# A change to a kernel

A Trainium2 kernel in raw Bass. Each change is traced through the code before it is run; then its result is given, and at the end why.

## The inputs

From the reference program:

~~~python
D_MODEL = 1024
BATCH = 1
SEQ = 256
DEPTH = 2
GRID_W = 64
CTX_LEN = 256
HEAD_DIM = 64
ATT_Q_HEADS = 8
ATT_KV_HEADS = 2
ATT_WINDOW = 128
ATT_BLOCK = 128
RET_HEADS = 4
RET_CHUNK = 128
RET_K_SCALE = HEAD_DIM ** -0.5
CONV_CH = 256
CONV_WIDTH = 31
ROPE_BASE = 10000.0
ROPE_FREQS = HEAD_DIM // 4
D_ATT = ATT_Q_HEADS * HEAD_DIM
D_RET = RET_HEADS * HEAD_DIM
D_MIX = D_ATT + D_RET + CONV_CH
ATT_KV_W = ATT_KV_HEADS * HEAD_DIM
C_ATT_K = 0
C_ATT_V = C_ATT_K + ATT_KV_W
C_RET_K = C_ATT_V + ATT_KV_W
C_RET_V = C_RET_K + D_RET
KV_COLS = C_RET_V + D_RET
C_ATT_Q = KV_COLS
C_RET_Q = C_ATT_Q + D_ATT
C_RET_G = C_RET_Q + D_RET
C_CONV = C_RET_G + D_RET
IN_COLS = C_CONV + 2 * CONV_CH
D_FF = 2816
N_EXPERTS = 8
TOP_K = 2
D_FF_EXPERT = 3584
N_DENSE = (DEPTH + 1) // 2
N_MOE = DEPTH // 2
EPS = 1e-6
NEG_INF = -1e30
kernel_name = 'hybrid_parallel_heads_dit_block'
~~~

The reference program's inputs, by name, type and shape:

~~~text
x: float32 [1, 256, 1024]
c: float32 [1, 1024]
ctx: float32 [1, 256, 1024]
c_ctx: float32 [1024]
ada_w: float32 [2, 1024, 6144]
ada_b: float32 [2, 6144]
norm1_w: float32 [2, 1024]
norm2_w: float32 [2, 1024]
w_in: float32 [2, 1024, 2304]
w_out: float32 [2, 1024, 1024]
q_norm_w: float32 [2, 64]
k_norm_w: float32 [2, 64]
attn_sink: float32 [2, 8]
ret_decay_f: float32 [2, 4]
ret_decay_b: float32 [2, 4]
ret_gn_w: float32 [2, 256]
conv_w: float32 [2, 31, 256]
conv_b: float32 [2, 256]
conv_ln_w: float32 [2, 256]
conv_ln_b: float32 [2, 256]
ffn_w_gate: float32 [1, 1024, 2816]
ffn_w_up: float32 [1, 1024, 2816]
ffn_w_down: float32 [1, 2816, 1024]
router_w: float32 [1, 1024, 8]
moe_w_gate: float32 [1, 8, 1024, 3584]
moe_w_up: float32 [1, 8, 1024, 3584]
moe_w_down: float32 [1, 8, 3584, 1024]
~~~

## The kernel

This version passes the check below. Parts that the changes do not touch are left out, as marked.

~~~python
from contextlib import ExitStack
import concourse.bass as bass
from concourse import mybir
ALU = mybir.AluOpType
ACT = mybir.ActivationFunctionType
AX = mybir.AxisListType
F32 = mybir.dt.float32
F32R = mybir.dt.float32r
I32 = mybir.dt.int32
P = 128
D_MODEL, SEQ, CTX_LEN, DEPTH = 1024, 256, 256, 2
HEAD_DIM, Q_HEADS, KV_HEADS, RET_HEADS = 64, 8, 2, 4
CONV_CH, CONV_WIDTH = 256, 31
D_FF, N_EXPERTS, D_FF_EXPERT = 2816, 8, 3584
GRID_W, ROPE_BASE, WINDOW = 64, 10000.0, 128
EPS = 1e-6
KT = D_MODEL // P
TT = SEQ // P
NT = 2 * TT
C_K, C_V, C_RK, C_RV, C_Q, C_RQ, C_RG, C_CONV, IN_COLS = 0, 128, 256, 512, 768, 1280, 1536, 1792, 2304
PCOLS = C_CONV
SLICE = 512
ITEM = KT * SLICE // 2
RAW = 4
PARTS = 4
FF_TILES = D_FF // P
EF_SLICES = D_FF_EXPERT // SLICE
PAIRS = N_EXPERTS // 2
PAIR_SLICES = 2 * EF_SLICES
# ... lines 30 to 35 stand in the diff
N_SMALL = 12
def shape_constants():
    import numpy as np
    part = np.arange(P)
# ... lines 40 to 59 left out
    tok = (np.arange(TT) * P)[None, :] + part[:, None]
    e = np.stack([np.stack([SEQ - 1 - tok, tok], -1), np.stack([tok + 1, SEQ - tok], -1)], 1)
# ... lines 62 to 71 stand in the diff
    at, places = 0, {}
    for name, a in out.items():
        places[name] = (at, a.shape[1])
        at += a.shape[1]
    return np.concatenate([a.astype(np.float32) for a in out.values()], axis=1), places
def build(nc, io, place):
    ctx = ExitStack()
    with ctx:
        def sb(name, shape, dt=F32):
            return ctx.enter_context(nc.sbuf_tensor(name, shape, dt))
        def sem(name):
            return ctx.enter_context(nc.semaphore(name))
        def phase(*tensors):
            guards = [nc.sbuf_tensor(name, [P, n], dt) for name, n, dt in tensors]
            handles = [g.__enter__() for g in guards]
            for g in reversed(guards):
                g.__exit__(None, None, None)
            return handles
# ... lines 90 to 92 left out
        ada = sb("ada", [P, 48, 2])
# ... lines 94 to 100 stand in the diff
        convw = sb("convw", [P, 2, CONV_WIDTH])
# ... lines 102 to 113 left out
        ssq = sb("ssq", [P, NT])
        rstd = sb("rstd", [P, NT])
# ... lines 116 to 127 left out
        lnt = sb("lnt", [P, 16])
# ... lines 129 to 133 left out
        bank = [ctx.enter_context(nc.psum_tensor(f"bank{i}", [P, 512], F32)) for i in range(8)]
        VB, AB, OB = bank[0:4], bank[4:7], bank[7]
        def table(name):
            a, n = place[name]
            return const[:, a:a + n]
        ident = table("identity")
        cos64 = table("cos").rearrange("p (t k) -> p t k", t=TT)
        sin64 = table("sin").rearrange("p (t a h f) -> p t a h f", t=TT, a=2, h=2)
# ... lines 142 to 149 stand in the diff
            ("gap_decay", (64 - 24 - 2) * KB - (4 * CBW + 8), F32), ("decay", 8 * KB, F32), ("SC", 8 * KB, F32), ("gb", 8 * KB, F32),
            ("PT", 4 * KB, F32), ("VW", 4 * KB, F32), ("hTr", 32 * KB, F32R), ("proj", 28 * KB, F32),
            ("QK", 10 * KB, F32), ("RO", 4 * KB, F32), ("ST", 2 * KB, F32), ("mask", 4 * KB, F32))
        _, heads_t, _, hTf_t, _, xn_t = phase(
            ("gap_heads", 96 * KB, F32), ("heads", 16 * KB, F32), ("gap_hTf", 16 * KB, F32), ("hTf", 16 * KB, F32),
            ("gap_xn", 12 * KB, F32), ("xn", 16 * KB, F32))
        _, SG_t, YG_t, _, HFr_t, HF_t = phase(
            ("gap_sg", 88 * KB, F32), ("SG", 4 * KB, F32), ("YG", 4 * KB, F32), ("gap_hfr", 32 * KB, F32),
            ("HFr", 44 * KB, F32R), ("HF", 4 * KB, F32))
        _, XEr_t, HTr_t, SA_t, ACC_t, PA_t, XF_t, HE_t, SCAT_t, _, SGE_t, GBX, YS = phase(
            ("gap_e", 96 * KB, F32), ("XEr", 16 * KB, F32R), ("HTr", 8 * KB, F32R), ("SA", 8 * KB, F32),
            ("ACC", 8 * KB, F32), ("PA", 9 * KB, F32), ("XF", 4 * KB, F32), ("HE", 4 * KB, F32),
            ("SCAT", 2 * KB, F32), ("gap_e2", 9 * KB, F32), ("SGE", 4 * KB, F32), ("GBX", 4 * KB, F32), ("YS", 4 * KB, F32))
# ... lines 163 to 169 stand in the diff
        dec = decay_t[:, :]
# ... lines 171 to 176 left out
        VW = VW_t[:, :].rearrange("p (t h d e) -> p t h d e", t=TT, h=RET_HEADS, d=2)
        hTr = hTr_t[:, :].rearrange("p (two k c) -> p two k c", two=2, k=KT)
        hTr_f = hTr_t[:, :].bitcast(F32).rearrange("p (two k c) -> p two k c", two=2, k=KT)
# ... lines 180 to 187 left out
        CV = AD_t[:, 0:1024].rearrange("p (t c) -> p t c", t=NT)
        hTf = hTf_t[:, :].rearrange("p (k c) -> p k c", k=KT)
        xn = xn_t[:, :].rearrange("p (t c) -> p t c", t=NT)
# ... lines 191 to 202 left out
        XF = XF_t[:, :].rearrange("p (k s) -> p k s", k=KT)
        WR = XF_t[:, :].rearrange("p (b i s) -> p b i s", b=2, i=4)
# ... lines 205 to 207 left out
        raw_loaded = [sem(f"raw_loaded{i}") for i in range(RAW)]
# ... lines 209 to 215 stand in the diff
        xe_high, xe_ready = sem("gathered_parts_high"), sem("gathered_parts_ready")
        ht_hi = sem("hidden_transposed_high")
        gate_half, up_half, down_half = sem("gate_half"), sem("up_half"), sem("down_half")
        v_full, v_done = sem("vector_bank_full"), sem("vector_bank_evacuated")
        a_full, a_done = sem("scalar_bank_full"), sem("scalar_bank_evacuated")
        tables_in, x_in, c_in = sem("tables_in"), sem("x_in"), sem("c_in")
        mask_in = sem("mask_in")
        small_in, bias_in, router_in = sem("small_in"), sem("bias_in"), sem("router_in")
        cond_ready = sem("cond_ready")
        mod_ready = sem("modulation_ready")
        sq_ready, rstd_ready, xn_ready = sem("squares_ready"), sem("rstd_ready"), sem("normalized_ready")
        x_ready = sem("residual_ready")
# ... lines 228 to 258 left out
            def after(s, n=1):
                seen[s] = seen.get(s, 0) + n
                eng.wait_ge(s, seen[s])
# ... lines 262 to 264 left out
            def step(ins):
                n[0] += 1
                ins.then_inc(s, 1)
                eng.wait_ge(s, n[0])
# ... lines 269 to 271 left out
        def cols(w, a, b, k0=0, k1=KT):
            return w[k0 * P:k1 * P, a:b].rearrange("(k p) n -> p k n", p=P)
        IN_SLICES = [(C_Q, C_RQ), (0, 384), (384, 768), (C_RQ, C_CONV), (C_CONV, IN_COLS)]
        HALVES = ((0, KT // 2), (KT // 2, KT))
# ... lines 276 to 289 stand in the diff
                for k0, k1 in HALVES:
                    items.append(([cols(io["w_in"][layer], a, b, k0, k1)], k1 - k0, b - a, n % 2, (n + layer) % 2))
# ... lines 292 to 298 left out
            if layer == 0:
                first["ffn"] = len(items)
                n = 0
# ... lines 302 to 315 stand in the diff
        for g in range(PAIR_SLICES):
# ... lines 317 to 327 left out
        last_use = {}
        job = {}
        @block.tensor
        def _(pe):
            after = counter(pe)
            n_v, n_a, n_i, n_u, n_norm = [0], [0], [0], [0], [0]
            def open_v(name=None):
                n = n_v[0]
                n_v[0] += 1
                if n >= len(VB):
                    pe.wait_ge(v_done, n - len(VB) + 1)
                if name:
                    job[name] = n
                return VB[n % len(VB)]
            def open_a(name=None):
                n = n_a[0]
                n_a[0] += 1
                if n >= len(AB):
                    pe.wait_ge(a_done, n - len(AB) + 1)
                if name:
                    job[name] = n
                return AB[n % len(AB)]
            def next_item():
                n = n_i[0]
                n_i[0] += 1
                _, k, width, _, s = items[n]
                pe.wait_ge(lo_ready, n + 1)
                hi, lo = (parts[:, s, i, 0:k * width].rearrange("p (k n) -> p k n", k=k) for i in range(2))
                return n, hi, lo
            def part_used(n, mm):
                n_u[0] += 1
                mm.then_inc(slot_used, 1)
                last_use[n] = (slot_used, n_u[0])
            def three(out, st, mv, start, stop):
# ... lines 362 to 413 stand in the diff
                                mm = three(outs[t][:, 0:b_ - a], (hTr[:, 0, k, tok], hTr[:, 1, k, tok]),
                                           (hi[:, k - k0, :], lo[:, k - k0, :]), k == 0, k == KT - 1)
                            if k1 == KT:
                                mm.then_inc(v_full if t % 2 == 0 else a_full, 1)
# ... lines 418 to 585 left out
            def dense_ffn():
                for p0 in range(0, FF_TILES, HALF_FF):
                    for f in range(p0, p0 + HALF_FF):
                        n, hi, lo = next_item()
                        for half in range(2):
# ... lines 591 to 607 stand in the diff
                                    tok = slice(t * P, (t + 1) * P)
                                    mm = three(outs[t][:, :], (HFr[:, 0, f, tok], HFr[:, 1, f, tok]),
                                               (hi[:, f - f0, :], lo[:, f - f0, :]), f == 0, f == HALF_FF - 1)
                                    if f == HALF_FF - 1:
                                        mm.then_inc(v_full, 1)
                            if f1 < HALF_FF:
# ... lines 614 to 619 stand in the diff
                pe.wait_ge(v_done, n_v[0] - 1)
# ... lines 621 to 629 left out
                nc.tensor.matmul(b[:, 0:8], table("before"), chosen[:, 0, :], start=True, stop=True)
                nc.tensor.matmul(b[:, 8:16], table("ones"), chosen[:, 0, :], start=True, stop=False)
                nc.tensor.matmul(b[:, 8:16], table("before"), chosen[:, 1, :], start=False, stop=True)
# ... lines 633 to 643 left out
            def experts(part):
                G, U, Y, T, M = bank[0], bank[1], bank[2:4], bank[4:6], bank[6:8]
# ... lines 646 to 725 left out
                scatter(PAIRS, -1)
# ... lines 727 to 736 stand in the diff
                states()
                retention(layer)
# ... lines 739 to 749 stand in the diff
            spread_gate(5, (0,))
# ... lines 751 to 757 left out
        def _(sp):
# ... lines 759 to 761 left out
            sp.dma_start(X[:, 0:TT, :], io["x"].rearrange("b (t p) n -> p (b t) n", p=P)).then_inc(x_in, 16)
            sp.dma_start(X[:, TT:NT, :], io["ctx"].rearrange("b (t p) n -> p (b t) n", p=P)).then_inc(x_in, 16)
            holder = [None] * RAW
# ... lines 765 to 771 stand in the diff
                part_w = width // len(srcs)
# ... lines 773 to 803 left out
        def _(act):
# ... lines 805 to 807 left out
            def take():
                n = n_a[0]
                n_a[0] += 1
                act.wait_ge(a_full, n + 1)
                return AB[n % len(AB)]
# ... lines 813 to 816 left out
            def split_to(stop):
                while n_hi[0] < stop:
                    n = n_hi[0]
                    n_hi[0] += 1
                    srcs, k, width, r, s = items[n]
                    loads[r] += len(srcs)
                    act.wait_ge(raw_loaded[r], 16 * loads[r])
                    if holders[s] is not None:
                        act.wait_ge(*last_use[holders[s]])
                    if n == first["ffn"] + 2:
                        act.wait_ge(v_full, job[("mixed", 0)])
# ... lines 828 to 833 stand in the diff
                act.dma_start(convwr[:, :], io["conv_w"][layer]).then_inc(small_in, 16)
                for dst, src in ((qkw[:, 0, :], "q_norm_w"), (qkw[:, 1, :], "k_norm_w"), (sink[:, :], "attn_sink"),
                                 (dlog[:, 0, :], "ret_decay_f"), (dlog[:, 1, :], "ret_decay_b"),
# ... lines 837 to 866 stand in the diff
            def gate_rows(rows, streams):
# ... lines 868 to 896 left out
            def experts(part):
                G, T, M = bank[0], bank[4:6], bank[6]
# ... lines 899 to 940 left out
            for layer in range(DEPTH):
                tiles = tiles_of(layer)
                nt = len(tiles)
                if layer == 0:
                    small_loads(0)
# ... lines 946 to 967 stand in the diff
                for s, (a, b_) in enumerate(IN_SLICES[:-1]):
# ... lines 969 to 991 left out
                for t in tiles:
                    for half in range(2):
                        n = job[("mix", layer, t, half)]
                        act.wait_ge(v_full, n + 1)
                        nc.scalar.activation(hTr[:, 0, 4 * half:4 * half + 4, t * P:(t + 1) * P],
                                             VB[n % len(VB)][:, :].rearrange("p (k n) -> p k n", k=4), ACT.Copy).then_inc(mix_hi, 1)
# ... lines 998 to 1008 stand in the diff
                        nc.scalar.activation(HFr[:, 0, f % HALF_FF, :], HF[:, f % 2, :], ACT.Copy).then_inc(ff_hi, 1)
                    for p0 in range(0, FF_TILES, HALF_FF):
                        for f in range(p0, p0 + HALF_FF):
                            b = take()
                            if f >= 2:
                                act.wait_ge(v_done, job[("up", f - 2)] + 1)
# ... lines 1015 to 1028 stand in the diff
            nc.scalar.activation(best[:, 3, :], best[:, 2, :], ACT.Exp).then_inc(lexp_out, 1)
            gate_rows(GBX[:, :].rearrange("p (s n) -> p s n", s=1), (0,))
# ... lines 1031 to 1038 left out
        def _(pool):
            after = counter(pool)
            step = stepper(pool, p_step)
# ... lines 1042 to 1054 stand in the diff
                    lo = 0 if t in tiles_of(layer) else 8
                    after(qss_ready)
                    rsqrt(qrs[:, t, lo:], qst[:, t, lo:], qss[:, t, lo:], 1.0 / HEAD_DIM).then_inc(qrs_ready, 1)
# ... lines 1058 to 1060 left out
                for t in range(TT):
                    val = proj[:, TT + t, C_RV:C_RV + 256].rearrange("p (h e) -> p h e", h=RET_HEADS)
                    for d in range(2):
                        ins = nc.gpsimd.tensor_tensor(VW[:, t, :, d, :], val,
                                                      dtok[:, 0, t, :, d].unsqueeze(2).broadcast_to([P, RET_HEADS, HEAD_DIM]),
                                                      ALU.mult)
                    ins.then_inc(vw_ready, 1)
                after(ro_var)
# ... lines 1069 to 1077 stand in the diff
            step = stepper(dve, v_step)
            n_v = [0]
            x_count = [0]
            n_lo = [0]
            def split_to(stop):
                while n_lo[0] < stop:
                    n = n_lo[0]
                    n_lo[0] += 1
                    _, k, width, r, s = items[n]
# ... lines 1087 to 1097 stand in the diff
                dve.wait_ge(v_full, n + 1)
                return VB[n % len(VB)]
            def emptied():
                dve.wait_ge(v_done, n_v[0])
            def tt(out, a, b, op):
                return nc.vector.tensor_tensor(out, a, b, op)
            def copy_out(out, src):
# ... lines 1105 to 1132 stand in the diff
                        k = 2 * kp + kk
# ... lines 1134 to 1139 stand in the diff
                for h in range(RET_HEADS):
                    ins = nc.vector.tensor_scalar(decay[:, h, :], ahead, dneg[:, h, 0:1], None, ALU.mult)
# ... lines 1142 to 1144 left out
                for h in range(RET_HEADS):
                    ins = tt(dtok[:, :, :, h, :].rearrange("p w t d -> p (w t) d"), expo,
# ... lines 1147 to 1323 left out
            def add_gated(half, t, last):
                s = t // TT
                y = YG[:, t % 2, :]
                x = X[:, t, half * 512:(half + 1) * 512]
                tt(y, take()[:, :], GB[:, s, half * 512:(half + 1) * 512], ALU.mult).then_inc(v_done, 1)
                emptied()
                ins = tt(x, x, y, ALU.add)
# ... lines 1331 to 1337 stand in the diff
                idx = table("experts").unsqueeze(1).broadcast_to([P, TT, N_EXPERTS])
# ... lines 1339 to 1391 left out
            def experts(part):
                U, Y, T, M = bank[1], bank[2:4], bank[4:6], bank[6:8]
# ... lines 1394 to 1457 left out
                with dve.Fori(1, PAIRS) as i:
# ... lines 1459 to 1485 stand in the diff
                attention(layer, att_base + NT)
                att_base += NT + 8 * len(tiles)
                conv_norm(layer)
                for t in tiles:
                    for half in range(2):
# ... lines 1491 to 1494 left out
                        tt(hTr[:, 1, k, tok], b[:, :].rearrange("p (k n) -> p k n", k=4), hTr_f[:, 0, k, tok], ALU.subtract)\
                            .then_inc(v_done, 1)
                O = first["out", layer]
# ... lines 1498 to 1511 stand in the diff
                        tt(HFr[:, 1, f % HALF_FF, :], HF[:, f % 2, :], HFr_f[:, 0, f % HALF_FF, :], ALU.subtract).then_inc(ff_lo, 1)
                    for p0 in range(0, FF_TILES, HALF_FF):
                        for f in range(p0, p0 + HALF_FF):
                            b = take()
                            dve.wait_ge(a_done, job[("gate", f)] + 1)
                            if f >= 2:
                                dve.wait_ge(ff_lo, f - 1)
# ... lines 1519 to 1534 stand in the diff
            place_tokens(0)
# ... lines 1536 to 1556 left out
    arrays, io = {}, {}
# ... lines 1558 to 1561 left out
        io[name] = nc.dram_tensor(f"in_{name}_dram", a.shape, _mybir.dt.from_np(a.dtype), kind="ExternalInput").ap()
# ... lines 1563 to 1566 left out
~~~

## The check

Each version is built for the chip and then run in the instruction-level simulator with its race detector on. The run must end, and the outputs must be finite and agree with the reference within bounds. A version can fail by a data race, a semaphore race, a deadlock, NaN or inf, wrong values, a read of memory that it has not written, or a refusal by the build. The simulator fills memory that was never written with NaN and refuses most reads of bytes that still belong to an earlier tile. The race detector takes semaphore waits and drains, with what follows from them, as order. Queue order serves between TensorE's matmuls and transposes, except in the row-tile case below; on another engine it does not order a compute instruction's write after an earlier compute instruction's read, whatever the distance. It also counts as data races, when nothing orders them, two engines on one PSUM bank and 32-partition quadrant, reads included; two matmuls from different row tiles of one tiling mode into one bank and quadrant; and two Pool instructions in which different Q7 cores both read or both write the same 16 partitions, the cores being counted from each operand's start partition. A wait on an engine's compute instruction covers its earlier compute instructions. Most reads of SBUF or PSUM bytes last written under another tensor's name are refused, padding included.

## Change 1, to the kernel above

~~~diff
--- before.py
+++ after.py
@@ -30,6 +30,10 @@
 PAIR_ITEMS = 6 * PAIR_SLICES
 GATHERS = N_EXPERTS + 1
 HALF_FF = FF_TILES // 2
+ADA_SLICES = 6 * D_MODEL // SLICE
+ADA_ROWS = 4 * ADA_SLICES
+ADA_ITEMS = 2 * ADA_SLICES
+COND_PAD = ADA_ROWS - 4
 CREDIT = 2
 TAPS = 2 * CONV_WIDTH
 BIG_NEG = -1.0e30
@@ -62,10 +66,12 @@
     out["exponents"] = e.reshape(P, -1)
     out["before"] = (part[:, None] < part[None, :]) * 1.0
     out["ones"] = np.ones((P, P))
-    fold = np.zeros((P, 2))
-    for r in range(4):
-        fold[r, r % 2] = 1.0
-    out["fold"] = fold
+    fold = np.zeros((P, ADA_SLICES, 2))
+    for s in range(ADA_SLICES):
+        for r in range(4):
+            fold[4 * s + r, s, r % 2] = 1.0
+        fold[4 * ADA_SLICES + s, s, :] = 1.0
+    out["fold"] = fold.reshape(P, -1)
     out["slots"] = np.tile(np.arange(P), (P, 1))
     out["experts"] = np.tile(np.arange(N_EXPERTS), (P, 1))
     out["mask"] = out.pop("mask")
@@ -94,7 +100,6 @@
         scl = sb("scl", [P, 2, KT, 2])
         cload = sb("cload", [P, 2, KT])
         condf = sb("condf", [P, KT, 2])
-        cond = sb("cond", [P, KT, 4], F32R)
         vrows = sb("vrows", [2 * KT + 2, P])
         vcols = sb("vcols", [P, 2 * KT + 2])
         convwr = sb("convwr", [CONV_WIDTH, CONV_CH])
@@ -142,8 +147,11 @@
         ahead, behind = table("ahead"), table("behind")
         expo = table("exponents").rearrange("p (w d) -> p w d", d=2)
         KB = 256
-        raw_t, parts_t, _, row_t = phase(("raw", 32 * KB, F32), ("parts", 64 * KB, F32R), ("gap_row", 32 * KB, F32),
-                                         ("row", 24 * KB, F32))
+        raw_t, parts_t = phase(("raw", 32 * KB, F32), ("parts", 64 * KB, F32R))
+        cond_t, row_t = [None] * DEPTH, [None] * DEPTH
+        for layer, place_kb in ((0, 80), (1, 24)):
+            _, cond_t[layer], row_t[layer] = phase((f"gap_cond{layer}", place_kb * KB, F32),
+                                                   (f"cond{layer}", KT * (2 * COND_PAD + 4), F32R), (f"row{layer}", SLICE, F32))
         CBW = SEQ + CONV_WIDTH - 1
         (_, AD_t, CB_t, AKT, _, decay_t, SC_t, gb, PT_t, VW_t, hTr_t, proj_t, QK_t, RO_t, ST_t, mask_t) = phase(
             ("gap_ad", 16 * KB, F32), ("AD", 8 * KB, F32), ("CB", 4 * CBW + 4 + 4, F32), ("AKT", 2 * KB, F32),
@@ -163,7 +171,9 @@
         raw = raw_t[:, :].rearrange("p (s n) -> p s n", s=RAW)
         parts = parts_t[:, :].rearrange("p (s two n) -> p s two n", s=PARTS, two=2)
         parts_f = parts_t[:, :].bitcast(F32).rearrange("p (s two n) -> p s two n", s=PARTS, two=2)
-        row = row_t[0:4, 0:6 * D_MODEL]
+        row = [t[:, :] for t in row_t]
+        cond = [t[:, :].rearrange("p (k c) -> p k c", k=KT) for t in cond_t]
+        cond_f32 = [t[:, :].bitcast(F32).rearrange("p (k c) -> p k c", k=KT) for t in cond_t]
         AD = AD_t[:, :].rearrange("p (h k) -> p h k", h=RET_HEADS)
         CB = CB_t[:, 0:4 * CBW].rearrange("p (c s n) -> p c s n", c=2, s=2)
         AKT = AKT[:, :]
@@ -209,7 +219,8 @@
         hi_ready, lo_ready = sem("weights_high_ready"), sem("weights_low_ready")
         slot_used = sem("parts_used")
         cond_hi, cond_f = sem("cond_high_ready"), sem("cond_silu_ready")
-        row_clear = sem("row_cleared")
+        cond_clear = sem("cond_cleared")
+        rows_full, rows_out, cols_full = sem("modulation_rows_full"), sem("modulation_rows_ready"), sem("modulation_columns_full")
         h_hi, h_lo = sem("h_high_ready"), sem("h_low_ready")
         mix_hi = sem("mix_high_ready")
         ff_hi, ff_lo = sem("ffn_high_ready"), sem("ffn_low_ready")
@@ -276,14 +287,15 @@
         items = []
         first = {}
         ff_split = [(0, 4), (4, 8), (8, HALF_FF)]
+        ada_after = []
+        def ada_item(layer, h, r, s):
+            w = io["ada_w"][layer][:, (h // 2) * SLICE:(h // 2 + 1) * SLICE].rearrange("(p k) n -> p k n", k=KT)
+            k0, k1 = HALVES[h % 2]
+            items.append(([w[:, k0:k1, :]], k1 - k0, SLICE, r, s))
         for layer in range(DEPTH):
-            first["ada", layer] = len(items)
-            n = 0
-            for s in range(12):
-                w = io["ada_w"][layer][:, s * SLICE:(s + 1) * SLICE].rearrange("(p k) n -> p k n", k=KT)
-                for k0, k1 in HALVES:
-                    items.append(([w[:, k0:k1, :]], k1 - k0, SLICE, n % RAW, (n + layer) % 3))
-                    n += 1
+            if layer == 0:
+                for h in range(ADA_ITEMS):
+                    ada_item(0, h, h % RAW, h % 3)
             first["in", layer] = len(items)
             n = 0
             for a, b in IN_SLICES:
@@ -302,14 +314,20 @@
                 for p0 in range(0, FF_TILES, HALF_FF):
                     for f in range(p0, p0 + HALF_FF):
                         items.append(([cols(io["ffn_w_gate"][0], f * P, (f + 1) * P), cols(io["ffn_w_up"][0], f * P, (f + 1) * P)],
-                                      KT, 2 * P, n % RAW, n % 3))
-                        n += 1
+                                      KT, 2 * P, n % 3, n % 3))
+                        ada_item(1, len(ada_after), (n + 1) % 3, (n + 1) % 3)
+                        ada_after.append(("tile", f))
+                        n += 2
                     for h in range(2):
-                        for f0, f1 in ff_split:
+                        for j, (f0, f1) in enumerate(ff_split):
                             items.append(([io["ffn_w_down"][0][(p0 + f0) * P:(p0 + f1) * P, h * SLICE:(h + 1) * SLICE]
-                                           .rearrange("(k p) n -> p k n", p=P)], f1 - f0, SLICE, n % RAW, n % 3))
+                                           .rearrange("(k p) n -> p k n", p=P)], f1 - f0, SLICE, n % 3, n % 3))
                             n += 1
-                assert n % 3 == 1
+                            if p0 == 0 and h == 0 and j < ADA_ITEMS - FF_TILES:
+                                ada_item(1, len(ada_after), n % 3, n % 3)
+                                ada_after.append(("down", j))
+                                n += 1
+                assert n % 3 == 1 and len(ada_after) == ADA_ITEMS
         BASE = len(items)
         loads_before = [sum(len(it[0]) for it in items if it[3] == s) for s in range(RAW)]
         order = []
@@ -362,52 +380,55 @@
                 nc.tensor.matmul(out, st[0], mv[0], start=start, stop=False)
                 nc.tensor.matmul(out, st[0], mv[1], start=False, stop=False)
                 return nc.tensor.matmul(out, st[1], mv[0], start=False, stop=stop)
-            def ada_rows():
-                pe.wait_ge(cond_ready, 1)
-                for s in range(12):
-                    b = open_v()
-                    for k0, k1 in HALVES:
-                        n, hi, lo = next_item()
-                        for k in range(k0, k1):
-                            nc.tensor.matmul(b[0:4, :], cond[:, k, :], hi[:, k - k0, :], start=(k == 0), stop=False)
-                            mm = nc.tensor.matmul(b[0:4, :], cond[:, k, :], lo[:, k - k0, :], start=False, stop=(k == KT - 1))
-                        if k0 == 0:
-                            part_used(n, mm)
-                    mm.then_inc(v_full, 1)
-                    last_use[n] = (v_full, n_v[0])
-                pe.wait_ge(v_done, n_v[0])
-                b = open_v()
-                for c in range(48):
-                    nc.tensor.matmul(b[:, 2 * c:2 * c + 2], row[:, c * P:(c + 1) * P], table("fold")[0:4, :],
-                                     start=True, stop=True)
+            n_h = [0]
+            def ada_product():
+                layer, h = divmod(n_h[0], ADA_ITEMS)
+                n_h[0] += 1
+                s, (k0, k1) = h // 2, HALVES[h % 2]
+                n, hi, lo = next_item()
+                for k in range(k0, k1):
+                    st = cond[layer][:, k, COND_PAD - 4 * s:COND_PAD - 4 * s + ADA_ROWS]
+                    nc.tensor.matmul(OB[0:ADA_ROWS, :], st, hi[:, k - k0, :], start=(h == 0 and k == 0), stop=False)
+                    mm = nc.tensor.matmul(OB[0:ADA_ROWS, :], st, lo[:, k - k0, :], start=False,
+                                          stop=(h == ADA_ITEMS - 1 and k == KT - 1))
+                if h < ADA_ITEMS - 1:
+                    part_used(n, mm)
+                else:
+                    mm.then_inc(rows_full, 1)
+                    last_use[n] = (rows_full, layer + 1)
+            def ada_columns(layer):
+                after(bias_in, 16)
                 after(small_in, 16 * N_SMALL)
-                nc.tensor.transpose(b[:, 96:96 + 2 * KT + 2], vrows[:, :], ident[0:2 * KT + 2, 0:2 * KT + 2])\
-                    .then_inc(v_full, 1)
-            def turn_normalized(streams, credits=False):
+                after(rows_out)
+                for j in range(SLICE // P):
+                    nc.tensor.matmul(OB[:, 24 * j:24 * j + 24], row[layer][0:ADA_ROWS + ADA_SLICES, j * P:(j + 1) * P],
+                                     table("fold")[0:ADA_ROWS + ADA_SLICES, :], start=True, stop=True)
+                nc.tensor.transpose(OB[:, 96:96 + 2 * KT + 2], vrows[:, :], ident[0:2 * KT + 2, 0:2 * KT + 2])\
+                    .then_inc(cols_full, 1)
+            def turn_normalized(streams, first_chunk=0, last_chunk=KT, credits=False):
                 signals = [down_half, down_done] * CREDIT if credits else []
-                for s in streams:
-                    after(xn_ready, TT)
-                    for kp in range(KT // 2):
-                        b = open_v() if s == 0 else open_a()
-                        for kk in range(2):
-                            for t in range(TT):
-                                k = 2 * kp + kk
-                                mm = nc.tensor.transpose(b[:, (kk * TT + t) * P:(kk * TT + t + 1) * P],
-                                                         xn[:, s * TT + t, k * P:(k + 1) * P], ident)
-                                if signals and not (kk and t == TT - 1):
-                                    mm.then_inc(signals.pop(), 1)
-                        mm.then_inc(v_full if s == 0 else a_full, 1)
-                    if s == 0:
-                        job[("normalized", n_norm[0])] = n_v[0]
-                n_norm[0] += 1
-            def modulated_in(streams):
-                after(h_lo, len(streams))
+                if first_chunk == 0:
+                    after(xn_ready, TT * len(streams))
+                for kp, s in [(kp, s) for kp in range(KT // 2) for s in streams][first_chunk:last_chunk]:
+                    b = open_v(("normalized", n_norm[0], kp, s)) if s == 0 else open_a(("normalized", n_norm[0], kp, s))
+                    for kk in range(2):
+                        for t in range(TT):
+                            k = 2 * kp + kk
+                            mm = nc.tensor.transpose(b[:, (kk * TT + t) * P:(kk * TT + t + 1) * P],
+                                                     xn[:, s * TT + t, k * P:(k + 1) * P], ident)
+                            if signals and not (kk and t == TT - 1):
+                                mm.then_inc(signals.pop(), 1)
+                    mm.then_inc(v_full if s == 0 else a_full, 1)
+                if last_chunk >= len(streams) * KT // 2:
+                    n_norm[0] += 1
             def project_in(layer):
                 for a, b_ in IN_SLICES[:-1]:
                     tiles = range(NT) if layer == 0 or b_ <= C_Q else range(TT)
                     outs = [(open_v if t % 2 == 0 else open_a)(("in", layer, a, t)) for t in tiles]
                     for k0, k1 in HALVES:
                         n, hi, lo = next_item()
+                        if a == C_Q:
+                            after(h_lo, KT // 2)
                         for t in tiles:
                             tok = slice(t * P, (t + 1) * P)
                             for k in range(k0, k1):
@@ -591,17 +612,24 @@
                             b = open_a(("gate", f)) if half == 0 else open_v(("up", f))
                             c0 = half * P
                             for k in range(KT):
+                                if f == 0 and half == 0 and k % (KT // 2) == 0:
+                                    after(h_lo, KT // 2)
                                 mm = three(b[:, :], (hi[:, k, c0:c0 + P], lo[:, k, c0:c0 + P]),
                                            (hTr[:, 0, k, :], hTr[:, 1, k, :]), k == 0, k == KT - 1)
                             mm.then_inc(a_full if half == 0 else v_full, 1)
                         last_use[n] = (v_full, n_v[0])
+                        if f == 0:
+                            after(cond_ready)
+                        ada_product()
                     if p0 == 0:
                         spread_gate(5, (0, 1))
                         pe.wait_ge(a_done, n_a[0])
                     after(ff_lo, HALF_FF)
+                    if p0:
+                        ada_columns(1)
                     for half in range(2):
                         outs = [open_v() for _ in range(NT)]
-                        for f0, f1 in ff_split:
+                        for j, (f0, f1) in enumerate(ff_split):
                             n, hi, lo = next_item()
                             for f in range(f0, f1):
                                 for t in range(NT):
@@ -614,6 +642,8 @@
                                 part_used(n, mm)
                             else:
                                 last_use[n] = (v_full, n_v[0])
+                            if p0 == 0 and half == 0 and ("down", j) in ada_after:
+                                ada_product()
             def routing():
                 b = open_v()
                 after(router_in, 16)
@@ -727,10 +757,17 @@
             after(tables_in, 16)
             for layer in range(DEPTH):
                 streams = (0, 1) if layer == 0 else (0,)
-                ada_rows()
-                after(mod_ready)
-                turn_normalized((0, 1))
-                modulated_in((0, 1))
+                if layer == 0:
+                    after(cond_ready)
+                    for _ in range(ADA_ITEMS - 4):
+                        ada_product()
+                    turn_normalized((0, 1), 0, KT - 1)
+                    for _ in range(4):
+                        ada_product()
+                    ada_columns(0)
+                    turn_normalized((0, 1), KT - 1, KT)
+                else:
+                    turn_normalized((0, 1))
                 project_in(layer)
                 turn_heads(layer)
                 turn_qk(layer)
@@ -739,11 +776,11 @@
                 attention(layer)
                 turn_conv(layer)
                 turn_mix(layer)
+                after(mod_ready)
                 spread_gate(2, streams)
                 project_out(layer)
                 turn_normalized(streams, credits=layer == 1)
                 if layer == 0:
-                    modulated_in(streams)
                     dense_ffn()
             routing()
             scatter_matrices(0)
@@ -765,7 +802,7 @@
             for n, (srcs, k, width, s, _) in enumerate(items):
                 if holder[s] is not None:
                     sp.wait_ge(lo_ready, holder[s] + 1)
-                if n in (first["ffn"] + 2, first["ffn"] + 3):
+                if n == first["ffn"] + 2:
                     sp.wait_ge(v_full, job[("mixed", 0)])
                 holder[s] = n
                 dst = raw[:, s, 0:k * width].rearrange("p (k n) -> p k n", k=k)
@@ -828,6 +865,8 @@
                     holders[s] = n
                     nc.scalar.activation(parts[:, s, 0, 0:k * width], raw[:, r, 0:k * width], ACT.Copy).then_inc(hi_ready, 1)
             def small_loads(layer):
+                b = io["ada_b"][layer]
+                act.dma_start(row[layer][ADA_ROWS:ADA_ROWS + ADA_SLICES, :], b.rearrange("(s n) -> s n", n=SLICE)).then_inc(bias_in, 16)
                 for r, name in ((0, "norm1_w"), (KT, "norm2_w"), (2 * KT, "conv_b")):
                     v = io[name][layer].rearrange("(k p) -> k p", p=P)
                     act.dma_start(vrows[r:r + v.shape[0], :], v).then_inc(small_in, 16)
@@ -837,30 +876,29 @@
                                  (gnw[:, :], "ret_gn_w"), (lnw[:, :], "conv_ln_w"), (lnb[:, :], "conv_ln_b")):
                     src = io[src][layer]
                     act.dma_start(dst, src.unsqueeze(0).broadcast_to([P, src.shape[0]])).then_inc(small_in, 16)
+            def mask_load():
                 a, n = place["mask"]
                 act.dma_start(mask_t[:, :], io["shape_tables"][:, a:a + n]).then_inc(mask_in, 16)
-                b = io["ada_b"][layer]
-                act.wait_ge(row_clear, layer + 1)
-                act.dma_start(row[0:2, :], b.unsqueeze(0).broadcast_to([2, b.shape[0]])).then_inc(bias_in, 16)
-            def squares(tiles):
+            def cond_high(layer):
+                after(cond_clear)
+                nc.scalar.activation(cond[layer][:, :, COND_PAD:COND_PAD + 2], condf[:, :, :], ACT.Copy).then_inc(cond_hi, 1)
+            def squares(tiles, x_in_tiles=True):
                 for t in tiles:
+                    if x_in_tiles:
+                        after(x_ready)
                     nc.scalar.activation(xn[:, t, :], X[:, t, :], ACT.Square, accum_out=ssq[:, t:t + 1]).then_inc(sq_ready, 1)
-            def modulate(which, s):
+            def modulate(which):
                 for kp in range(KT // 2):
                     b = take()
                     for kk in range(2):
                         k = 2 * kp + kk
-                        ins = nc.scalar.activation(hTf[:, k, s * SEQ:(s + 1) * SEQ], b[:, kk * SEQ:(kk + 1) * SEQ], ACT.Identity,
-                                                   bias=ada[:, 3 * which * KT + k, s:s + 1], scale=scl[:, which, k, s:s + 1])
+                        ins = nc.scalar.activation(hTf[:, k, SEQ:2 * SEQ], b[:, kk * SEQ:(kk + 1) * SEQ], ACT.Identity,
+                                                   bias=ada[:, 3 * which * KT + k, 1:2], scale=scl[:, which, k, 1:2])
                     ins.then_inc(a_done, 1)
-            def high_parts(streams):
-                for s in streams:
-                    if s == 0:
-                        act.wait_ge(v_done, job[("normalized", n_norm[0])])
-                    else:
-                        act.wait_ge(a_done, n_a[0])
-                    c = slice(s * SEQ, (s + 1) * SEQ)
-                    nc.scalar.activation(hTr[:, 0, :, c], hTf[:, :, c], ACT.Copy).then_inc(h_hi, 1)
+                    for s, done in ((0, v_done), (1, a_done)):
+                        act.wait_ge(done, job[("normalized", n_norm[0], kp, s)] + 1)
+                        k, c = slice(2 * kp, 2 * kp + 2), slice(s * SEQ, (s + 1) * SEQ)
+                        nc.scalar.activation(hTr[:, 0, k, c], hTf[:, k, c], ACT.Copy).then_inc(h_hi, 1)
                 n_norm[0] += 1
             def copy_out(out, src):
                 nc.scalar.activation(out, src, ACT.Copy).then_inc(a_done, 1)
@@ -946,22 +984,20 @@
                     act.wait_ge(c_in, 32)
                     nc.scalar.activation(condf[:, :, :], cload[:, :, :].rearrange("p s k -> p k s"), ACT.Silu).then_inc(cond_f, 1)
                     act.wait_ge(cond_f, 1)
-                    nc.scalar.activation(cond[:, :, 0:2], condf[:, :, :], ACT.Copy).then_inc(cond_hi, 1)
+                    cond_high(0)
                     split_to(3)
+                    mask_load()
                     act.wait_ge(x_in, 32)
-                else:
-                    after(x_ready)
-                    small_loads(1)
-                squares(range(NT))
+                squares(range(NT), x_in_tiles=layer > 0)
+                if layer:
+                    mask_load()
                 after(dneg_ready)
                 step(nc.scalar.activation(dln[:, :, :], dneg[:, :, :], ACT.Exp))
                 nc.scalar.activation(dln[:, :, :], dln[:, :, :], ACT.Ln, bias=1.0).then_inc(dln_ready, 1)
-                A, W = first["ada", layer], first["in", layer]
-                for s in range(12):
-                    split_to(min(A + 2 * s + 5, W + 2))
+                W = first["in", layer]
+                split_to(W + 2)
                 after(mod_ready)
-                modulate(0, 1)
-                high_parts((0, 1))
+                modulate(0)
                 after(dexp_in)
                 nc.scalar.activation(decay, decay, ACT.Exp).then_inc(dexp_out, 1)
                 nc.scalar.activation(dtok[:, :, :, :, :], dtok[:, :, :, :, :], ACT.Exp).then_inc(dexp_out, 1)
@@ -998,11 +1034,11 @@
                 gate_rows(GB, (0, 1) if layer == 0 else (0,))
                 O = first["out", layer]
                 split_to(O + 4 if layer else O + 7)
-                after(x_ready)
                 squares(tiles)
                 if layer == 0:
-                    modulate(1, 1)
-                    high_parts((0, 1))
+                    small_loads(1)
+                    cond_high(1)
+                    modulate(1)
                     n = first["ffn"] + 3
                     def hidden_high(f):
                         act.wait_ge(v_done, job[("up", f)] + 1)
@@ -1015,14 +1051,13 @@
                             nc.scalar.activation(SG[:, f % 2, :], b[:, :], ACT.Silu).then_inc(a_done, 1)
                             if f > p0:
                                 hidden_high(f - 1)
-                            n += 1
+                            n += 2
                             split_to(n)
                         hidden_high(p0 + HALF_FF - 1)
                         if p0 == 0:
                             gate_rows(GB, (0, 1))
-                        for _ in range(2 * len(ff_split)):
-                            n += 1
-                            split_to(n)
+                        n += 2 * len(ff_split) + (ADA_ITEMS - FF_TILES if p0 == 0 else 0)
+                        split_to(n)
             for n in range(PARTS):
                 split_expert(0, n, 0)
             after(lexp_in)
@@ -1042,13 +1077,15 @@
             def rsqrt(out, mid, src, scale):
                 step(nc.gpsimd.tensor_scalar(mid, src, scale, EPS, ALU.mult, ALU.add))
                 return nc.gpsimd.tensor_tensor(out, mid, nhalf[:, 0:out.shape[1]], ALU.pow)
+            def root_squares(nt):
+                for t in range(nt):
+                    after(sq_ready)
+                    rsqrt(rstd[:, t:t + 1], lnt[:, t:t + 1], ssq[:, t:t + 1], 1.0 / D_MODEL).then_inc(rstd_ready, 1)
             step(nc.gpsimd.memset(nhalf[:, :], -0.5))
             for layer in range(DEPTH):
                 nt = len(tiles_of(layer))
-                if layer:
-                    after(x_ready)
-                after(sq_ready, NT)
-                rsqrt(rstd[:, :], lnt[:, 0:NT], ssq[:, :], 1.0 / D_MODEL).then_inc(rstd_ready, 1)
+                root_squares(NT)
+                pool.wait_ge(mod_ready, layer + 1)
                 pool.wait_ge(lo_ready, first["in", layer])
                 nc.gpsimd.memset(CB, 0.0).then_inc(pad_ready, 1)
                 for t in range(NT):
@@ -1069,9 +1106,7 @@
                 rsqrt(lnr[:, 0:4 * nt], lnt[:, 0:4 * nt], lnv[:, 0:4 * nt], 1.0 / HEAD_DIM).then_inc(ro_rstd, 1)
                 after(cv_var)
                 rsqrt(lnr[:, 0:nt], lnt[:, 0:nt], bag[:, 0:nt, 1], 1.0).then_inc(cv_rstd, 1)
-                after(x_ready)
-                after(sq_ready, nt)
-                rsqrt(rstd[:, 0:nt], lnt[:, 0:nt], ssq[:, 0:nt], 1.0 / D_MODEL).then_inc(rstd_ready, 1)
+                root_squares(nt)
         @block.vector
         def _(dve):
             after = counter(dve)
@@ -1087,11 +1122,6 @@
                     dve.wait_ge(hi_ready, n + 1)
                     nc.vector.tensor_tensor(parts[:, s, 1, 0:k * width], raw[:, r, 0:k * width], parts_f[:, s, 0, 0:k * width],
                                             ALU.subtract).then_inc(lo_ready, 1)
-            def low_parts(streams):
-                for s in streams:
-                    after(h_hi)
-                    c = slice(s * SEQ, (s + 1) * SEQ)
-                    tt(hTr[:, 1, :, c], hTf[:, :, c], hTr_f[:, 0, :, c], ALU.subtract).then_inc(h_lo, 1)
             def take():
                 n = n_v[0]
                 n_v[0] += 1
@@ -1105,28 +1135,35 @@
                 nc.vector.tensor_copy(out, src).then_inc(v_done, 1)
             def per_group(v, width):
                 return v.unsqueeze(2).broadcast_to([P, v.shape[1], width])
+            def cond_low(layer):
+                c = COND_PAD
+                zeros = ident[:, 0:2 * c + 4].unsqueeze(1).broadcast_to([P, KT, 2 * c + 4])
+                nc.vector.tensor_scalar(cond[layer][:, :, :], zeros, 0.0, None, ALU.mult).then_inc(cond_clear, 1)
+                after(cond_hi)
+                tt(cond[layer][:, :, c + 2:c + 4], condf[:, :, :], cond_f32[layer][:, :, c:c + 2], ALU.subtract).then_inc(cond_ready, 1)
             def ada_columns(layer):
-                A, W = first["ada", layer], first["in", layer]
-                split_to(A + 3)
-                after(bias_in, 16)
-                for s in range(12):
-                    split_to(min(A + 2 * s + 4, W + 2))
-                    part = row[:, s * SLICE:(s + 1) * SLICE]
-                    tt(part, take()[0:4, :], part, ALU.add).then_inc(v_done, 1)
-                    split_to(min(A + 2 * s + 5, W + 2))
-                b = take()
-                nc.vector.tensor_copy(vcols[:, :], b[:, 96:96 + 2 * KT + 2])
-                copy_out(ada[:, :, :], b[:, 0:96].rearrange("p (c s) -> p c s", s=2))
-                emptied()
+                after(rows_full)
+                nc.vector.tensor_copy(row[layer][0:ADA_ROWS, :], OB[0:ADA_ROWS, :]).then_inc(rows_out, 1)
+                after(cols_full)
+                nc.vector.tensor_copy(vcols[:, :], OB[:, 96:96 + 2 * KT + 2])
+                step(nc.vector.tensor_copy(ada[:, :, :].rearrange("p (s j) r -> p j s r", s=ADA_SLICES),
+                                           OB[:, 0:96].rearrange("p (j s r) -> p j s r", s=ADA_SLICES, r=2)))
                 for which in range(2):
                     c = (1 + 3 * which) * KT
                     ins = nc.vector.scalar_tensor_tensor(scl[:, which, :, :], ada[:, c:c + KT, :], 1.0,
                                                          vcols[:, which * KT:(which + 1) * KT].unsqueeze(2).broadcast_to([P, KT, 2]), ALU.add, ALU.mult)
                 ins.then_inc(mod_ready, 1)
-            def normalize(which, tiles):
-                after(rstd_ready)
+                dve.wait_ge(mod_ready, layer + 1)
+            def scale_tokens(tiles):
                 for t in tiles:
+                    after(rstd_ready)
                     nc.vector.tensor_scalar(xn[:, t, :], X[:, t, :], rstd[:, t:t + 1], None, ALU.mult).then_inc(xn_ready, 1)
+            def modulate(which, streams):
+                def low(kp):
+                    for s in streams:
+                        after(h_hi)
+                        k, c = slice(2 * kp, 2 * kp + 2), slice(s * SEQ, (s + 1) * SEQ)
+                        tt(hTr[:, 1, k, c], hTf[:, k, c], hTr_f[:, 0, k, c], ALU.subtract).then_inc(h_lo, 1)
                 for kp in range(KT // 2):
                     b = take()
                     for kk in range(2):
@@ -1134,6 +1171,10 @@
                         ins = nc.vector.tensor_scalar(hTf[:, k, 0:SEQ], b[:, kk * SEQ:(kk + 1) * SEQ], scl[:, which, k, 0:1],
                                                       ada[:, 3 * which * KT + k, 0:1], ALU.mult, ALU.add)
                     ins.then_inc(v_done, 1)
+                    if streams and kp:
+                        low(kp - 1)
+                if streams:
+                    low(KT // 2 - 1)
             def decay_arguments():
                 after(dln_ready)
                 step(tt(dneg[:, :, :], dmin[:, :, :], dln[:, :, :], ALU.subtract))
@@ -1331,7 +1372,6 @@
                 if last:
                     ins.then_inc(x_ready, 1)
                     x_count[0] += 1
-                    dve.wait_ge(x_ready, x_count[0])
             def route():
                 L, first, second, chosen = top[:, 1, :, :], top[:, 2, :, :], top[:, 3, :, :], top[:, 0, :, :]
                 tmp, comb = top[:, 4, :, :], top[:, 5, :, :]
@@ -1459,27 +1499,27 @@
                     pair(i, False)
                 expert_out(PAIRS, -1)
                 add_scattered(PAIRS, -1)
-            def clear_rows():
-                nc.vector.memset(row, 0.0).then_inc(row_clear, 1)
-            clear_rows()
-            dve.wait_ge(cond_hi, 1)
-            tt(cond[:, :, 2:4], condf[:, :, :], cond[:, :, 0:2].bitcast(F32), ALU.subtract).then_inc(cond_ready, 1)
             dve.wait_ge(tables_in, 16)
+            cond_low(0)
             att_base = 0
             for layer in range(DEPTH):
                 tiles = tiles_of(layer)
                 layer_negm = 0 if layer == 0 else 8 * NT
-                if layer:
-                    clear_rows()
-                after(small_in, 16 * N_SMALL)
+                if layer == 0:
+                    split_to(3)
+                    after(small_in, 16 * N_SMALL)
                 nc.vector.tensor_scalar(nsink[:, :], sink[:, :], -1.0, None, ALU.mult)
                 logit = dlog[:, :, :].rearrange("p d h -> p h d")
                 nc.vector.tensor_scalar(dmin[:, :, :], logit, 0.0, None, ALU.min)
                 nc.vector.scalar_tensor_tensor(dneg[:, :, :], logit, -1.0, logit, ALU.mult, ALU.min)\
                     .then_inc(dneg_ready, 1)
-                ada_columns(layer)
-                normalize(0, range(NT))
-                low_parts((0, 1))
+                if layer == 0:
+                    split_to(ADA_ITEMS - 6)
+                scale_tokens(range(NT))
+                split_to(first["in", layer] + 2)
+                if layer == 0:
+                    ada_columns(0)
+                modulate(0, (0, 1))
                 decay_arguments()
                 projections(layer)
                 retention(layer, att_base + NT)
@@ -1498,14 +1538,17 @@
                 for half in range(2):
                     split_to(O + 2 * half + 3 if half == 0 or layer == 0 else O + 4)
                     for t in tiles:
-                        add_gated(half, t, half == 1 and t == tiles[-1])
+                        add_gated(half, t, half == 1)
                     if half == 0:
                         split_to(O + 4)
                 if layer == 0:
                     split_to(O + 7)
-                normalize(1, tiles)
+                dve.wait_ge(x_ready, x_count[0])
                 if layer == 0:
-                    low_parts((0, 1))
+                    cond_low(1)
+                scale_tokens(tiles)
+                modulate(1, (0, 1) if layer == 0 else ())
+                if layer == 0:
                     n = first["ffn"] + 3
                     def hidden_low(f):
                         after(ff_hi)
@@ -1519,16 +1562,20 @@
                             tt(HF[:, f % 2, :], b[:, :], SG[:, f % 2, :], ALU.mult).then_inc(v_done, 1)
                             if f > p0:
                                 hidden_low(f - 1)
-                            n += 1
+                            n += 2
                             split_to(n)
                         hidden_low(p0 + HALF_FF - 1)
+                        if p0:
+                            after(small_in, 16 * N_SMALL)
+                            ada_columns(1)
                         for half in range(2):
                             for j in range(len(ff_split)):
                                 if j == len(ff_split) - 1:
                                     for t in tiles:
-                                        add_gated(half, t, p0 > 0 and half == 1 and t == tiles[-1])
-                                n += 1
+                                        add_gated(half, t, p0 > 0 and half == 1)
+                                n += 2 if p0 == 0 and half == 0 and ("down", j) in ada_after else 1
                                 split_to(n)
+                    dve.wait_ge(x_ready, x_count[0])
             for n in range(PARTS):
                 split_expert(0, n, 0)
             route()
~~~

### Trace

1. The hunks, in order.
- Constants: ADA_SLICES=12, ADA_ROWS=48, ADA_ITEMS=24, COND_PAD=44.
- Table `fold` becomes [P, 24]; partitions 48..59 carry the bias selector.
- `cond` and `row` become per-layer tensors, at 80 KB (layer 0) and 24 KB (layer 1).
- Semaphores: `row_clear` goes; `cond_clear`, `rows_full`, `rows_out`, `cols_full` arrive.
- Items: layer 0 keeps 24 ada items; layer 1's are interleaved into the ffn items, with raw and part slots n%3.
- PE: `ada_product` accumulates in OB (bank 7); `ada_columns`; chunked `turn_normalized`; `h_lo` waits inside `project_in` and `dense_ffn`.
- SP: the gate on first["ffn"]+3 is dropped.
- ACT: bias and mask loads move; per-tile squares, per-chunk modulate, new `split_to` targets in the ffn.
- Pool: per-tile rsqrt, and a wait on `mod_ready`.
- DVE: `cond_low`, `ada_columns`, `scale_tokens`, chunked `modulate`, `x_ready` once per tile, new `split_to` targets.

2. Is the padded cond window in bounds? The row is 2*44+4=92 columns. Slice s=0 takes 44:92, s=5 takes 24:72, s=11 takes 0:48. The four live columns 44..47 land on output rows 4s..4s+3, and `fold[4*s+r, s, r%2]` sums them. Bias row 48+s is selected by `fold[48+s, s, :]`. The output order (j, s, r) matches `"p (s j) r -> p j s r"`. Shapes and values agree.

3. Do the new places collide? cond0 and row0 span 80 KB to about 84.9 KB, which is part slot 3; layer 0's ada items use h%3 and the in items use slots 0 and 1. `gb` lies there too, but gate writers follow `mod_ready`. cond1 and row1 span bytes 24576..29568, over raw slot 3, CB and the start of AKT. They are first written behind layer 0's `x_ready`, and Pool's next CB memset follows `pool.wait_ge(mod_ready, layer + 1)`. The ffn items' raw slots are now n%3, so slot 3 stays free. Item first+2 is still held on the "mixed" job.

4. Does layer 0's start block? PE runs products 0..19, then seven chunks: four `open_v` on four banks and three `open_a` on three banks, so no evacuation is needed. Then come four products and the columns. DVE splits to 18, scales (needing only ACT's squares and Pool), then splits to 26. Part slots for items 24 and 25 wait for items 21 and 22, which PE reaches without `mod_ready`. Chunk (3,1) needs `a_done` 1, given by ACT after `mod_ready`. This start runs through.

5. Is OB disturbed? `turn_normalized` uses VB and AB only. The attention write to OB comes after `h_lo`, which DVE signals after reading the columns. The bodies of attention and `spread_gate` are left out.

6. `h_lo` is incremented 4 kp × 2 streams = 8 times per modulate with streams (0, 1); PE takes 4 before k=0 and 4 before k=4. `x_ready` increments are 4 (out, layer 0), 4 (ffn) and 2 (out, layer 1); the squares consume 4, 4 and 2. With `dve.wait_ge(x_ready, ...)` moved out of `add_gated`, the YG reuse two tiles later is still covered by `emptied()`.

7. Squares of layer 1 write xn (156..172 KB), overlapping HFr. A tile's `x_ready` follows its matmul at f=10. If the unprinted HFr view is (two, f, c), as its indexing suggests, the remaining matmuls read low part f=10 at 170..172 KB, which only tile 3 overwrites, after its own signal. That ordering appears to hold.

8. How far ahead do the ffn splits run? ACT starts with `n = first["ffn"] + 3`. At p0=0 there are 11 tiles at `n += 2`, giving +22, then 6+2=8. At p0=11 there are +22 and then +6. The total is 58, so the last call is `split_to(first["ffn"] + 61)`. The ffn items number 22 tiles + 24 ada + 12 down = 58, and the layer-1 ada block is gone, so first["in", 1] = W = first["ffn"]+58. The last call is therefore `split_to(W + 3)`. DVE's count is the same: 22 + 8 + 22 + 6.

9. Can three in items be split ahead? They are appended with raw slot `n % 2` and part slot `(n + layer) % 2`. For layer 1, W takes part slot 1, W+1 slot 0, and W+2 slot 1 again. Before the change the three items ahead were ada items, with part slots (n+1)%3 = 1, 2, 0, all distinct. Now ACT, splitting W+2, finds `holders[1]` equal to W and issues `act.wait_ge(*last_use[holders[s]])`, waiting for PE's use of item W.

10. When does PE use item W? It is the first item of `project_in(1)`, slice C_Q. There `after(h_lo, KT // 2)` stands before the first matmul and asks for h_lo ≥ 20 after the 16 of layer 0. Those increments come from DVE's layer-1 `modulate`, after `scale_tokens`, after Pool's `rstd_ready`, after `sq_ready` from ACT's layer-1 `squares`. ACT issues those squares only after the blocked `split_to(n)`. DVE is stuck as well: its last `split_to` waits `hi_ready` for W+2 before it leaves layer 0.

11. Does anything cap the call? The printed `split_to` is `while n_hi[0] < stop` with no clamp, and the main code's own `split_to(W + 2)` shows the two-slot limit. Whichever instruction carries `last_use[W]`, it belongs to PE's layer-1 projection, so the cycle stands.

12. The cycle ACT → PE → DVE → Pool → ACT closes on every schedule, at the end of layer 0's ffn. No earlier certain fault was found. The forecast is a hang.

Verdict before the run: it deadlocks (chance of passing: 4 in 100).

### Result

The version deadlocked.

~~~text
DeadlockException: Deadlock detected!
simulate(): machine quiescent with 34 timeline(s) still parked — deadlock:
  core 0 I-10437: parked on SemWait { wait: SyncWait { sync_type: semaphore, id: 105, ant_name: Some("weights_low_ready"), wait_mode: sem_ge_imm, wait_value: Some(99), wait_reg: None }, receive_overhead_ns: 0 }
  core 0 I-12348: parked on SemWait { wait: SyncWait { sync_type: semaphore, id: 106, ant_name: Some("parts_used"), wait_mode: sem_ge_imm, wait_value: Some(62), wait_reg: None }, receive_overhead_ns: 8 }
  core 0 I-14396: parked on SemWait { wait: SyncWait { sync_type: semaphore, id: 137, ant_name: Some("squares_ready"), wait_mode: sem_ge_imm, wait_value: Some(9), wait_reg: None }, receive_overhead_ns: 35 }
[cut]
~~~

## Trying a fix

Steps 8 to 10 found it. With W = 96, SP likely waits for `weights_low_ready` 99 and ACT for `parts_used` 62, likely W's `last_use`. Pool waits for `squares_ready` 9, layer 1's first. Both final ffn `split_to` calls need the two-item limit. The message is cut.

~~~diff
--- before.py
+++ after.py
@@ -1058,5 +1058,5 @@
                             gate_rows(GB, (0, 1))
                         n += 2 * len(ff_split) + (ADA_ITEMS - FF_TILES if p0 == 0 else 0)
-                        split_to(n)
+                        split_to(min(n, first["in", 1] + 2))
             for n in range(PARTS):
                 split_expert(0, n, 0)
@@ -1575,5 +1575,5 @@
                                         add_gated(half, t, p0 > 0 and half == 1)
                                 n += 2 if p0 == 0 and half == 0 and ("down", j) in ada_after else 1
-                                split_to(n)
+                                split_to(min(n, first["in", 1] + 2))
                     dve.wait_ge(x_ready, x_count[0])
             for n in range(PARTS):
~~~

The cap leaves W+2 to layer 1, whose squares can then start. W and W+1 take part slots 1 and 0, held by down items 55 and 57; PE finishes both without layer 1 work. Only the last call on each engine shrinks, so earlier counts stay. The risk is a second fault in layer 1 or the experts, never reached: overlays under `row1`, `cond1` and `xn`, or left-out splits. The printed orders there appear sound, so passing is likelier than not. Chance of passing: 76 in 100.

The patched version passed the check.

The run confirms the cap on both engines: layer 1 and the experts finish in the simulator; it was not run on a chip. The patch cures the fault, giving up only the early split of W+2. No run tested either hunk alone. "With W = 96" rests on left-out lines, since it takes layer 0's `out` block as four items.

## Why change 1 failed

The rule comes from the code: a semaphore wait whose increment depends on that wait never ends. Before the change, the items split ahead at the end of the ffn were layer 1's ada items. Their three part slots were distinct, and PE consumed them in `ada_rows()`, ahead of any wait on layer 1's squares. A chip would hang too, as the hang page of the Trainium skill lists unsatisfiable semaphore waits among the causes (not run).

The trace in hindsight. The deciding steps are 8, 9 and 10, and they hold. Step 5 left the bodies of attention and `spread_gate` open, and step 7 guessed the HFr view. The failing run got past layer 0's start, which bears out step 4. The patched version keeps the lines of steps 5 and 7 and passes, so no fault stands there in the simulator; the pass does not prove the guessed view. Step 10 could have added that PE first stops at `xn_ready` in `turn_normalized`, ahead of `h_lo`; the cycle is the same.

To carry over. When a change moves items within a prefetch list, recount where each fixed lookahead now ends, and check that each slot it waits for can be freed without work that the waiting engine does only after that wait.
